# A change to a kernel

A Trainium2 kernel in raw Bass. Each change is traced through the code before it is run; then its result is given, and at the end why.

## The inputs

From the reference program:

~~~python
D_MODEL = 1024
BATCH = 1
SEQ = 512
DEPTH = 2
HEAD_DIM = 64
N_Q_HEADS = 12
N_KV_HEADS_A = 4
N_MEM_HEADS = 4
N_MEM = 256
MIX_WIDTH = (N_Q_HEADS + N_MEM_HEADS) * HEAD_DIM
W_IN_A = (N_Q_HEADS + 2 * N_KV_HEADS_A + N_MEM_HEADS) * HEAD_DIM
W_IN_B = (3 * N_Q_HEADS + N_MEM_HEADS) * HEAD_DIM
WINDOW = 128
BLOCK = 128
GRID_W = 64
NA_ROWS_MAX = 8
NA_COLS = 16
D_FF = -(-8 * D_MODEL // (3 * 256)) * 256
N_LAYERS_A = (DEPTH + 1) // 2
N_LAYERS_B = DEPTH // 2
EPS = 1e-6
NEG_INF = -1e30
N_META = 16
D_CONV = 512
CONV_A_WIDTH = 3
DN_HEADS = 4
DN_HEAD_DIM = 128
DN_DIM = DN_HEADS * DN_HEAD_DIM
DN_CONV_WIDTH = 4
DN_CHUNK = 64
D_MIX = D_CONV + DN_DIM
IN_DIM = 3 * D_CONV + 4 * DN_DIM + 2 * DN_HEADS
SWA_HEADS = 16
SWA_KV_HEADS = 4
SWA_HEAD_DIM = 64
SWA_WINDOW = 128
SWA_BLOCK = 128
D_FF_2 = 2816
FFN_CONV_WIDTH = 3
N_EVEN = (DEPTH + 1) // 2
N_ODD = DEPTH // 2
_drawn_inputs = setup_inputs
def setup_inputs(seed=0):
    out = dict(first_inputs(seed))
    for name, value in second_inputs(seed + 1).items():
        if name != "x":
            out[name + "_2"] = value
    return out
def setup_inputs(seed=0):
    import zlib
    import numpy as np
    out = dict(_drawn_inputs(seed))
    spreads = {}
    factors = {'norm_mix': 3.776,
     'norm_mem': 8.0,
     'sink_a': 78.351,
     'dn_norm_w_2': 3.446,
     'swa_q_norm_w_2': 8.0,
     'swa_k_norm_w_2': 8.0,
     'swa_sinks_2': 8.0}
    for name, (base, spread) in spreads.items():
        noise = np.random.default_rng([zlib.crc32(name.encode()), seed]).standard_normal(out[name].shape)
        drawn = base * np.exp(spread * noise) if base else spread * noise
        out[name] = __import__('jax').numpy.asarray(drawn.astype(out[name].dtype))
    for name, factor in factors.items():
        out[name] = (out[name] * factor).astype(out[name].dtype)
    return out
~~~

## The kernel

This version passes the check below. Parts that the changes do not touch are left out, as marked.

~~~python
import math
from contextlib import ExitStack, contextmanager
import concourse.bass as bass
from concourse import mybir
P = 128
D = 1024
DT = D // P
META = 16
SEQ = 512
TOK = META + SEQ
HALF = TOK // 2
MEM = 256
HD = 64
FF_T = 2816 // P
FF_G = 2
FF_J = FF_T // FF_G
UP, DOWN = DT, FF_J
EPS = 1e-6
NEG = -1e30
RING = 2
BANK = 512
# ... lines 22 to 24 left out
RPB_R, RPB_C, GRID = 15, 31, 64
# ... lines 26 to 28 left out
class Stage:
    def __init__(self, kind, slab0, norm0, nh0, pair0, tile0, tn0, ffn0, blk=None, src=None, gain=None, after=None,
                 nf=None, nv=None, nt=None, blocks=None, bias=None, sink=None, qt=None, kt=None, group=None, y=None,
                 layer=None, conv=None, y2=None, what=None, n=None):
        self.kind, self.blk, self.layer = kind, blk, layer
        self.slab0, self.norm0, self.nh0, self.pair0 = slab0, norm0, nh0, pair0
        self.tile0, self.tn0, self.ffn0 = tile0, tn0, ffn0
        self.src, self.gain, self.after = src, gain, after
        self.nf, self.nv = nf, nv
# ... lines 38 to 43 stand in the diff
    kinds = []
    def slabs(n, size):
        kinds.extend([size] * n)
        c["slab"] += n
    def add(kind, **kw):
        out.append(Stage(kind, **{k + "0": v for k, v in c.items()}, **kw))
        return out[-1]
    def norm(src, gain, blk):
        after = "loads" if gain <= 1 else "final" if gain == 6 else "slabs"
# ... lines 53 to 76 left out
    a_blocks = [dict(q=META + P * b, nq=P, keys=[(META + P * max(b - 1, 0), P * (min(b + 1, 3) - max(b - 1, 0) + 1))],
                     chunks=[(P * i, P, max(b - 1, 0) + i) for i in range(min(b + 1, 3) - max(b - 1, 0) + 1)],
                     bias=P if b == 0 else 0) for b in range(4)]
    n_blocks = [dict(q=META + P * b, nq=P, keys=[(META, SEQ)], chunks=[(P * i, P, i) for i in range(4)],
                     bias=(RPB_R // 2 - 1 - 2 * b) * GRID) for b in range(4)]
# ... lines 82 to 84 left out
    for b in range(4):
        first = max(b - 1, 0)
        n = b - first + 1
        s_blocks.append(dict(q=META + P * b, nq=P, keys=[(META + P * first, P * n), (0, META)],
                             chunks=[(P * i, P, first + i) for i in range(n)] + [(P * n, META, 4)],
                             bias=P if b == 0 else 0))
# ... lines 91 to 109 left out
    tail(7, 2, 0, True)
    norm("x", 8, 2)
    proj(10, 2, 2)
    add("tn", what="qk", n=10)
# ... lines 114 to 119 stand in the diff
    pe = ["rows", "kk", "kq", "at"]
    dve = ["kc", "vc", "gb", "row", "dcol", "dlast", "dt", "dtm", "dl", "dlm", "a1", "a", "qk", "at",
           "x1", "x", "xt1", "xt"]
    act = ["erow", "edec", "elast", "edt", "edl"]
# ... lines 124 to 131 left out
def build(nc, d):
# ... lines 133 to 137 left out
    with ctx:
        def sb(name, shape, dt=f32):
            return ctx.enter_context(nc.sbuf_tensor(name, shape, dt))
        def sem(name):
            return ctx.enter_context(nc.semaphore(name))
        x = sb("x", [P, DT, TOK])
        h_hi = sb("h_hi", [P, DT, TOK], f32r)
        h_lo = sb("h_lo", [P, DT, TOK], f32r)
        raw = sb("raw", [P, RING, DOWN * P])
        w_hi = sb("w_hi", [P, RING, DOWN * P], f32r)
        w_lo = sb("w_lo", [P, RING, DOWN * P], f32r)
        cst = sb("cst", [P, d["consts"].shape[1]])
        ident, ones, halves, tri = (cst[:, i * P:(i + 1) * P] for i in range(4))
# ... lines 151 to 159 left out
        o += 2 * FF_T * 3
        a_taps = vec[:, o:o + 12].rearrange("p (j k) -> p j k", k=3)
        dn_taps = vec[:, o + 12:o + 60].rearrange("p (j k) -> p j k", k=4)
        dn_gain, q_gain, k_gain, eps_col = (vec[:, o + 60 + i:o + 61 + i] for i in range(4))
# ... lines 164 to 169 stand in the diff
            at = nc.sbuf_base
            sb(name, [P, words])
            used = [0]
            def place(tag, shape, dt=f32, at_word=None):
                if at_word is not None:
                    used[0] = at_word
                size = math.prod(shape[1:])
# ... lines 177 to 185 left out
        mem_in = big("mem_in", [P, DT, MEM], f32, 0)
# ... lines 187 to 190 left out
        conv_y = big("conv_y", [P, 4, TOK])
# ... lines 192 to 201 left out
        sq = small("sq", [P, 2, TOK], f32, 4096)
        rstd = small("rstd", [P, TOK])
        normed = small("normed", [P, 2, TOK])
# ... lines 205 to 208 left out
        root = small("root", [P, 2, TOK], f32, 4096 + 2 * TOK)
        normed_o = small("normed_o", [P, 2, TOK])
# ... lines 211 to 217 left out
        after_eq, before = (dn_cst[:, i * P:(i + 1) * P] for i in range(2))
# ... lines 219 to 227 left out
        ps = ctx.enter_context(nc.psum_tensor("ps", [P, 8 * BANK], f32))
        def bank(k):
            return ps[:, k * BANK:(k + 1) * BANK]
        def chunks(blk):
            return {0: [(0, 0, MEM)], 1: [(0, META, SEQ)], 2: [(0, 0, HALF), (BANK, HALF, HALF)]}[blk]
        def acc(s, blk):
            v = ps[:, s * 2 * BANK:(s + 1) * 2 * BANK]
            if blk == 2:
                return v.rearrange("p (c n) -> p c n", c=2)[:, :, 0:HALF]
            return v[:, 0:chunks(blk)[0][2]]
        def halves_of(t, blk):
            return t.rearrange("p (c n) -> p c n", c=2) if blk == 2 else t
        def span(blk):
            return slice(chunks(blk)[0][1], chunks(blk)[-1][1] + chunks(blk)[-1][2])
        def quad(k, n):
            return ps[:, k * BANK:k * BANK + DN_H * n].rearrange("p (h n) -> p h n", h=DN_H)
        def tn_segments(st):
            return {"l2": (qkv, [(0, 4, float(P) ** -0.5), (4, 4, 1.0)], 1.0),
                    "qk": (qk, [(0, 8, q_gain), (8, 2, k_gain)], 1.0 / HD),
                    "head": (qkv, [(8, 4, dn_gain)], 1.0 / P)}[st.what]
        loaded = sem("loaded")
        raw_full = [sem(f"raw_full{s}") for s in range(RING)]
# ... lines 250 to 256 stand in the diff
        pt_done, pt_ready, pv_done, inv_ready, rec_ready = (
            sem(n) for n in ("pt_done", "pt_ready", "pv_done", "inv_ready", "rec_ready"))
        y_moved, y_ready, y_hi_ready, y_lo_ready = (sem(n) for n in ("y_moved", "y_ready", "y_hi_ready", "y_lo_ready"))
        alibi_full, rpb_full, rpb_masked = sem("alibi_full"), sem("rpb_full"), sem("rpb_masked")
        silu_ready, prod_ready, act_hi_ready, act_ready = (
            sem(n) for n in ("silu_ready", "prod_ready", "act_hi_ready", "act_ready"))
        padded_zero, gate_ready, tap_done, conv_ready = (
            sem(n) for n in ("padded_zero", "gate_ready", "tap_done", "conv_ready"))
# ... lines 265 to 271 stand in the diff
        n_dn0, n_dn = delta_steps(META), delta_steps(P)
        def peeled(loop, n, body):
            body(0)
            if n > 1:
                with loop(1, n) as i:
                    body(i)
# ... lines 278 to 309 left out
        def counted(value):
            return not isinstance(value, int) or value >= 1
        block = ctx.enter_context(nc.Block())
        @block.sync
        def _(sp):
# ... lines 315 to 328 left out
            def stream(upto):
                nonlocal at
                upto = min(upto, n_slabs)
                while at < upto:
                    size = kinds[at]
                    end = at
                    while end < upto and kinds[end] == size:
                        end += 2
                    src, first, q0 = d["slabs8" if size == UP else "slabs11"], seen[size], at // 2
                    if at == 0:
                        for s in range(RING):
                            load_slabs(0, s, size, src, s)
                        at, seen[size] = at + 2, seen[size] + 2
                        continue
                    with sp.Fori(0, (end - at) // 2) as i:
                        for s in range(RING):
                            load_slabs(i + q0, s, size, src, 2 * i + first + s)
                    seen[size] += end - at
                    at = end
# ... lines 348 to 387 left out
        def _(pool):
# ... lines 389 to 393 left out
            def stream(upto):
                nonlocal at
                upto = min(upto, n_slabs)
                while at < upto:
                    size, end = kinds[at], at
                    while end < upto and kinds[end] == size:
                        end += 2
                    q0 = at // 2
                    with pool.Fori(0, (end - at) // 2) as i:
                        for s in range(RING):
                            split_lo(i + q0, s, size)
                    at = end
            def attend(st):
                nb = len(st.blocks)
                t = slice(0, TOK) if st.bias == "band" else slice(META, TOK)
                def split(hi, lo, src, done):
                    nc.gpsimd.tensor_copy(hi, src).then_inc(hi_staged, 1)
                    pool.wait_ge(hi_staged, done)
                    return nc.gpsimd.tensor_tensor(lo, src, hi.bitcast(f32), ALU.subtract)
# ... lines 413 to 470 left out
                if st.nt > 2:
                    with pool.Fori(2, st.nt) as i:
                        tile(i)
                for b in range(nb - 3, nb):
# ... lines 475 to 481 stand in the diff
                    attend(st)
            stream(n_slabs)
        @block.scalar
        def _(act):
            def split_hi(q, s, size=UP):
                if isinstance(q, int) and 2 * q + s >= n_slabs:
                    return
                act.wait_ge(raw_full[s], 16 * q + 16)
# ... lines 490 to 513 stand in the diff
                    act.wait_ge(normed_ready, DT * st.nh0 + k + 1)
                    nc.scalar.activation(h_hi[:, k, t], normed[:, k % 2, t], ACT.Copy).then_inc(h_hi_ready, 1)
            def attend(st):
                off = 1 if st.sink is None else 0
# ... lines 518 to 553 left out
                def step(p):
# ... lines 555 to 574 left out
            def ffn(st):
                g0 = st.ffn0 * FF_T
                for g in range(FF_G):
                    q0 = (st.slab0 + g * (2 * FF_J + DT)) // 2
                    def body(j, ahead):
                        done = j + g0 + g * FF_J
                        split_hi(j + q0 + 1, 0, ahead)
                        if st.conv:
                            c0 = done - 2 * FF_T
                            act.wait_ge(pe_done, 2 * (j + q0) + 1)
                            act.wait_ge(padded_zero, st.ffn0 + 1)
                            nc.scalar.activation(halves_of(padded[:, 0, 3:3 + TOK], 2), acc(0, 2), ACT.Copy)\
                                .then_inc(acc_free[0], 1)
                            act.wait_ge(conv_ready, c0 + 1)
                            act.wait_ge(prod_ready, done)
                            nc.scalar.activation(silu_g[:, :], conv[:, 0, :], ACT.Silu).then_inc(silu_ready, 1)
                        else:
                            act.wait_ge(pe_done, 2 * (j + q0) + 1)
                            if not isinstance(done, int) or done >= 1:
                                act.wait_ge(prod_ready, done)
                            nc.scalar.activation(silu_g[:, span(st.blk)], acc(0, st.blk), ACT.Silu)\
                                .then_inc(acc_free[0], 1)
                        split_hi(j + q0 + 1, 1, ahead)
                    body(0, UP)
# ... lines 599 to 609 stand in the diff
                with act.Fori(0, 6) as i:
                    for s in range(RING):
                        split_hi(i + (q0 + 7), s)
                    for s in range(RING):
                        act.wait_ge(ev_conv, 2 * i + s + 1)
                        nc.scalar.activation(qkv[:, 2 * i + s, :], conv[:, s, :], ACT.Silu).then_inc(ev_silu, 1)
                with act.Fori(0, 2) as i:
                    for s in range(RING):
                        split_hi(i + (q0 + 13), s)
                    for s in range(RING):
                        act.wait_ge(pe_done, 2 * (i + q0 + 12) + s + 1)
                        nc.scalar.activation(halves_of(zed[:, 2 * i + s, :], 2), acc(s, 2), ACT.Silu)\
                            .then_inc(acc_free[s], 1)
                act.wait_ge(ba_dve, 4)
                nc.scalar.activation(dn_s[:, 1, :, :], ba[:, :, 0:DN_H], ACT.Exp, scale=-1.0).then_inc(ba_act, 1)
                nc.scalar.activation(dn_s[:, 3, :, :], dn_s[:, 2, :, :], ACT.Exp).then_inc(ba_act, 1)
                nc.scalar.activation(ea[:, :], a_log, ACT.Exp).then_inc(ba_act, 1)
                act.wait_ge(ba_act, 2)
                nc.scalar.activation(dn_s[:, 3, :, :], dn_s[:, 3, :, :], ACT.Ln, bias=1.0).then_inc(ba_act, 1)
            def tile_norm(st):
                buf, segs, scale = tn_segments(st)
                done = st.tn0
                for start, n, _ in segs:
                    def body(i):
                        for s in range(RING):
                            nc.scalar.activation(sq[:, s, :], buf[:, 2 * i + s + start, :], ACT.Square)\
                                .then_inc(tn_sq, 1)
                        for s in range(RING):
                            j = 2 * i + s + done
# ... lines 639 to 646 stand in the diff
                        for s in range(RING):
                            act.wait_ge(acc_free[s], st.slab0 // 2)
                    if st.what == "head":
                        act.wait_ge(d_dve, dn_prev(2, 5))
                    peeled(act.Fori, n // 2, body)
                    done += n
            def delta():
                def chunk(c, n):
# ... lines 655 to 658 left out
                    nc.scalar.activation(erow[:, :, 0:n], row[:, :, 0:n], ACT.Exp).then_inc(d_act, 1)
                    nc.scalar.activation(edec[0:n, :], dcol[0:n, :], ACT.Exp).then_inc(d_act, 1)
# ... lines 661 to 665 left out
                    for s in levels:
                        need(1, ("z", s))
                        nc.scalar.activation(z_m[0:n, :, 0:n], quad(4, n)[0:n], ACT.Copy).then_inc(d_act, 1)
                    need(1, "vn")
                    nc.scalar.activation(v_new[0:n, :, :], quad(5, P)[0:n], ACT.Copy).then_inc(d_act, 1)
# ... lines 671 to 676 left out
            for st in stages:
                if st.kind == "norm":
                    norm(st)
                elif st.kind == "memkv":
                    split_ahead(st.slab0 // 2, 4)
# ... lines 682 to 688 stand in the diff
                    ffn(st)
                elif st.kind == "even":
                    even(st)
                elif st.kind == "tn":
# ... lines 693 to 696 left out
        def _(pe):
            def begin(q, s):
                pe.wait_ge(lo_done, 2 * q + s + 1)
                if not isinstance(q, int) or q >= 1:
                    pe.wait_ge(acc_free[s], q)
            def slab(q, s, blk, nb=UP, hi=h_hi, lo=h_lo):
                begin(q, s)
                for k in range(nb):
                    wk = slice(k * P, (k + 1) * P)
# ... lines 706 to 710 left out
                last.then_inc(pe_done, 1)
            def slab_tokens(q, s, toks):
                begin(q, s)
                for j, (t0, n) in enumerate(toks):
                    out = ps[0:n, s * 2 * BANK + j * P:s * 2 * BANK + (j + 1) * P]
                    for k in range(DT):
                        wk = slice(k * P, (k + 1) * P)
                        for w, a in ((w_hi, h_hi), (w_hi, h_lo), (w_lo, h_hi)):
                            last = nc.tensor.matmul(out, a[:, k, t0:t0 + n], w[:, s, wk],
# ... lines 720 to 749 stand in the diff
                    for s in range(RING):
                        slab_tokens(q0, s, toks)
                else:
                    with pe.Fori(0, st.nv // 2) as i:
                        for s in range(RING):
                            slab_tokens(i + q0, s, toks)
            def attend(st):
# ... lines 757 to 799 left out
                def step(p):
# ... lines 801 to 805 left out
                for s in range(RING):
                    pe.wait_ge(acc_free[s], st.slab0 // 2)
# ... lines 808 to 811 left out
                else:
                    over_pairs(pe.Fori, st, step)
                last = last_pair(st)
                values(last.back(1))
# ... lines 816 to 830 stand in the diff
                    for k in range(DT):
                        for w, a in ((w_ba_hi, h_hi), (w_ba_hi, h_lo), (w_ba_lo, h_hi)):
                            last = nc.tensor.matmul(bank(4)[0:n, 8 * c:8 * c + 8], a[:, k, t0:t0 + n], w[:, k, :],
                                                    start=(k == 0 and w is w_ba_hi and a is h_hi),
                                                    stop=(k == DT - 1 and w is w_ba_lo))
                last.then_inc(ba_done, 1)
            def tile_norm(st):
                buf, segs, _ = tn_segments(st)
                done = st.tn0
# ... lines 840 to 851 left out
            def delta():
# ... lines 853 to 901 left out
            for st in stages:
# ... lines 903 to 906 left out
                elif st.kind == "proj":
                    proj(st)
                elif st.kind == "att":
# ... lines 910 to 916 stand in the diff
                elif st.kind == "ffn":
                    ffn(st)
                elif st.kind == "even":
# ... lines 920 to 925 left out
        def _(dve):
# ... lines 927 to 932 left out
            def loop(first, end):
                settle()
                with dve.Fori(first, end) as i:
                    yield i
                    settle()
            def wait(sem_, value):
                settle()
                dve.wait_ge(sem_, value)
            def stt(*a, **kw):
                settle()
                busy[0] = True
                return nc.vector.scalar_tensor_tensor(*a, **kw)
            def tt(*a, **kw):
                settle()
                busy[0] = True
                return nc.vector.tensor_tensor(*a, **kw)
# ... lines 949 to 952 left out
            def copy(*a, **kw):
                settle()
                busy[0] = True
                return nc.vector.tensor_copy(*a, **kw)
            def recip(*a, **kw):
                settle()
                busy[0] = True
                return nc.vector.reciprocal(*a, **kw)
# ... lines 961 to 964 left out
            def fill(*a, **kw):
                settle()
                busy[0] = True
# ... lines 968 to 978 stand in the diff
                    if st.src == "final":
# ... lines 980 to 996 stand in the diff
                    for s in range(RING):
                        ended(q, s)
                        copy(mk[:, layer, s, :], acc(s, 0)).then_inc(acc_free[s], 1)
                    for s in range(RING):
                        ended(q + 1, s)
                        copy(mv[:, layer, :, s * P:(s + 1) * P],
                                              acc(s, 0).rearrange("p (b n) -> p b n", b=2)).then_inc(acc_free[s], 1)
            def proj(st):
                q0 = st.slab0 // 2
                with loop(0, st.nf // 2) as i:
                    for s in range(RING):
                        ended(i + q0, s)
                        copy(halves_of(qk[:, 2 * i + s, span(st.blk)], st.blk), acc(s, st.blk))\
                            .then_inc(acc_free[s], 1)
# ... lines 1011 to 1027 left out
            def attend(st):
                scale = HD ** -0.5
                def bias(p):
                    c = p.c
                    if st.bias in ("alibi", "rpb"):
                        return bias_sb[:, p.tile_slot, :, c["bias"]:c["bias"] + p.n]
# ... lines 1034 to 1056 left out
                def invert(p):
# ... lines 1058 to 1060 left out
                    recip(p_inv[0:p.nq, p.slot, :], p_sum[0:p.nq, p.slot, :]).then_inc(inv_ready, 1)
                def normalise(p):
                    wait(y_moved, p.count + 1)
                    y = y_sb[:, p.slot, 0:p.nq]
                    tt(y, y, bank(6 + p.slot)[:, P:P + p.nq], ALU.mult).then_inc(y_ready, 1)
                def step(p):
# ... lines 1067 to 1069 left out
                    if p.back(2).exists:
                        normalise(p.back(2))
                over_pairs(loop, st, step)
                last = last_pair(st)
# ... lines 1074 to 1089 stand in the diff
                    def body(j):
                        done = j + st.ffn0 * FF_T + g * FF_J
                        if st.conv:
                            c0 = done - 2 * FF_T
                            layer = st.ffn0 - 2
                            wait(acc_free[0], j + q0 + 1)
                            w = [ffn_taps[:, layer, j + g * FF_J, k:k + 1] for k in range(3)]
                            ts(conv[:, 0, :], padded[:, 0, 3:3 + TOK], w[2], None, ALU.mult)\
                                .then_inc(tap_done, 1)
                            wait(tap_done, 2 * c0 + 1)
                            stt(conv[:, 0, :], padded[:, 0, 2:2 + TOK], w[1], conv[:, 0, :],
                                                           ALU.mult, ALU.add).then_inc(tap_done, 1)
                            wait(tap_done, 2 * c0 + 2)
                            stt(conv[:, 0, :], padded[:, 0, 1:1 + TOK], w[0], conv[:, 0, :],
                                                           ALU.mult, ALU.add).then_inc(conv_ready, 1)
                            wait(silu_ready, c0 + 1)
                        else:
                            wait(acc_free[0], j + q0 + 1)
                        ended(j + q0, 1)
                        tt(halves_of(prod[:, t], st.blk), halves_of(silu_g[:, t], st.blk),
                                                acc(1, st.blk), ALU.mult).then_inc(acc_free[1], 1)
                        wait(acc_free[1], j + q0 + 1)
                        copy(act_hi[:, j, t], prod[:, t]).then_inc(prod_ready, 1)
                        wait(prod_ready, done + 1)
                        tt(act_lo[:, j, t], prod[:, t], act_hi[:, j, t].bitcast(f32),
                                                ALU.subtract).then_inc(act_ready, 1)
                    wait(pe_done, 2 * q0)
                    if st.conv:
# ... lines 1118 to 1129 stand in the diff
                    k = n - 1 - j
                    sh = slice(3 - j, 3 - j + TOK)
                    if j == 0:
                        ins = ts(out, src[:, sh], w[k], None, ALU.mult)
                    else:
                        wait(sem_, first + j)
                        ins = stt(out, src[:, sh], w[k], out, ALU.mult, ALU.add)
                    if j < n - 1:
                        ins.then_inc(sem_, 1)
# ... lines 1139 to 1144 stand in the diff
                wait(ba_dve, 1)
                tt(w_ba_lo[:, :, :], w_ba[:, :, :], w_ba_hi[:, :, :].bitcast(f32), ALU.subtract)\
                    .then_inc(ba_dve, 1)
                wait(padded_zero, 2)
                with loop(0, 4) as i:
                    ended(i + q0, 0)
                    copy(halves_of(prod[:, :], 2), acc(0, 2)).then_inc(acc_free[0], 1)
                    wait(acc_free[0], i + q0 + 1)
                    ended(i + q0, 1)
                    tt(halves_of(padded[:, 0, 3:3 + TOK], 2), halves_of(prod[:, :], 2), acc(1, 2),
                                            ALU.mult).then_inc(acc_free[1], 1)
                    wait(acc_free[1], i + q0 + 1)
# ... lines 1157 to 1184 left out
                wait(head_step, 2)
# ... lines 1186 to 1188 left out
                stt(dn_s[:, 3, :, :], dn_s[:, 0, :, :], 0.0, dn_s[:, 3, :, :], ALU.max,
                                               ALU.add).then_inc(head_step, 1)
                ts(dn_s[:, 1, :, :], dn_s[:, 1, :, :], 1.0, None, ALU.add).then_inc(head_step, 1)
                wait(head_step, 4)
                stt(gate[:, :, :], dn_s[:, 3, :, :], -1.0,
                                               ea[:, :].unsqueeze(1).to_broadcast([P, 5, DN_H]), ALU.mult, ALU.mult)\
                    .then_inc(head_step, 1)
                recip(beta[:, :, :], dn_s[:, 1, :, :]).then_inc(head_step, 1)
                wait(head_step, 6)
            def tile_norm(st):
# ... lines 1199 to 1232 stand in the diff
                    t0 = 0 if isinstance(c, int) else P * c + (META - P)
                    def need(which, name):
                        wait((None, d_pe, d_dve, d_act)[which], dn_at(which, c, name))
# ... lines 1236 to 1245 left out
                    copy(kc[:, :, 0:n], qkv[:, 4:8, tok]).then_inc(d_dve, 1)
# ... lines 1247 to 1299 left out
                wait(tn_out, 8)
# ... lines 1301 to 1306 left out
            for st in stages:
                if st.kind == "norm":
                    norm(st)
                elif st.kind == "memkv":
                    memkv(st)
                elif st.kind == "proj":
                    proj(st)
# ... lines 1314 to 1320 stand in the diff
                    even(st)
                elif st.kind == "tn":
                    tile_norm(st)
                elif st.kind == "delta":
# ... lines 1325 to 1371 left out
    for layer in range(2):
# ... lines 1373 to 1419 left out
~~~

## The check

Each version is built for the chip and then run in the instruction-level simulator with its race detector on. The run must end, and the outputs must be finite and agree with the reference within bounds. A version can fail by a data race, a semaphore race, a deadlock, NaN or inf, wrong values, a read of memory that it has not written, or a refusal by the build. The simulator fills memory that was never written with NaN and refuses most reads of bytes that still belong to an earlier tile.

## Change 1, to the kernel above

~~~diff
--- before.py
+++ after.py
@@ -38,6 +38,7 @@
         self.nt, self.blocks, self.bias, self.sink = nt, blocks, bias, sink
         self.qt, self.kt, self.group, self.y = qt, kt, group, y
         self.conv, self.y2, self.what, self.n = conv, y2, what, n
+        self.next_norm = None
 def plan():
     out = []
     c = dict(slab=0, norm=0, nh=0, pair=0, tile=0, tn=0, ffn=0)
@@ -114,6 +115,9 @@
     c["tn"] += 10
     att(nt=8, blocks=s_blocks, bias="band", sink=1, qt=0, kt=8, group=4, y=0, layer=3)
     tail(9, 2, 1, True)
+    for a, b in zip(out, out[1:]):
+        if b.kind == "norm" and b.after == "slabs":
+            a.next_norm = b
     return out, kinds
 def delta_steps(n):
     levels = [s for s in range(1, LEVELS) if (1 << s) < n]
@@ -164,6 +168,7 @@
         rows = sb("rows", [P, 12 + 16 + 8])
         sinks = [rows[:, 0:12], rows[:, 12:28]]
         a_log, dt_bias = rows[:, 28:32], rows[:, 32:36]
+        sq_sum = sb("sq_sum", [P, TOK])
         mk = sb("mk", [P, 2, 2, MEM])
         mv = sb("mv", [P, 2, 2, 2 * P])
         def region(name, words):
@@ -250,7 +255,8 @@
         hi_done, lo_done, pe_done = sem("hi_done"), sem("lo_done"), sem("pe_done")
         acc_free = [sem(f"acc_free{s}") for s in range(RING)]
         x_done = sem("x_done")
-        sq_ready, ssq_done, std_ready, rstd_ready = (sem(n) for n in ("sq_ready", "ssq_done", "std_ready", "rstd_ready"))
+        sq_ready, sq_added, ssq_done, ln_ready, rstd_ready = (
+            sem(n) for n in ("sq_ready", "sq_added", "ssq_done", "ln_ready", "rstd_ready"))
         normed_ready, h_hi_ready, h_ready = (sem(n) for n in ("normed_ready", "h_hi_ready", "h_ready"))
         hi_staged, qk_staged, v_staged, s_done, s_read, max_ready, p_ready = (
             sem(n) for n in ("hi_staged", "qk_staged", "v_staged", "s_done", "s_read", "max_ready", "p_ready"))
@@ -265,7 +271,8 @@
         ev_in, ev_tap, ev_conv, ev_silu = (sem(n) for n in ("ev_in", "ev_tap", "ev_conv", "ev_silu"))
         ba_done, ba_dve, ba_act = sem("ba_done"), sem("ba_dve"), sem("ba_act")
         tn_sq, tn_ms, tn_rt, tn_r, tn_out = (sem(n) for n in ("tn_sq", "tn_ms", "tn_rt", "tn_r", "tn_out"))
-        head_step, y2_ready = sem("head_step"), sem("y2_ready")
+        head_step, head_ready, head_hi, head_lo, gated_hi, gated_lo = (
+            sem(n) for n in ("head_step", "head_ready", "head_hi", "head_lo", "gated_hi", "gated_lo"))
         d_pe, d_dve, d_act = sem("d_pe"), sem("d_dve"), sem("d_act")
         stored = sem("stored")
         N_LOADS = 9
@@ -475,7 +482,36 @@
                     y_lo(st.nt - 2, b)
                 for b in range(nb):
                     y_lo(st.nt - 1, b)
+            def norm_lo(st):
+                stream(st.slab0 + 2)
+                t = span(st.blk)
+                for k in range(DT):
+                    pool.wait_ge(h_hi_ready, DT * st.nh0 + k + 1)
+                    nc.gpsimd.tensor_tensor(h_lo[:, k, t], normed[:, k % 2, t], h_hi[:, k, t].bitcast(f32),
+                                            ALU.subtract).then_inc(h_ready, 1)
+            def gated_split(st):
+                pool.wait_ge(ba_done, 1)
+                for s in range(RING):
+                    pool.wait_ge(acc_free[s], st.slab0 // 2)
+                for m in range(4):
+                    nc.gpsimd.tensor_copy(h_hi[:, m, :], conv_y[:, m, :]).then_inc(gated_hi, 1)
+                    pool.wait_ge(gated_hi, m + 1)
+                    nc.gpsimd.tensor_tensor(h_lo[:, m, :], conv_y[:, m, :], h_hi[:, m, :].bitcast(f32),
+                                            ALU.subtract).then_inc(gated_lo, 1)
+            def head_split():
+                for j in range(4):
+                    pool.wait_ge(head_hi, j + 1)
+                    nc.gpsimd.tensor_tensor(h_lo[:, 4 + j, :], normed_o[:, j % 2, :],
+                                            h_hi[:, 4 + j, :].bitcast(f32), ALU.subtract).then_inc(head_lo, 1)
             for st in stages:
+                if st.kind == "norm" and st.src != "final":
+                    norm_lo(st)
+                if st.kind == "delta":
+                    stream(st.slab0)
+                    gated_split(st)
+                    stream(st.slab0 + 2)
+                if st.kind == "tn" and st.what == "head":
+                    head_split()
                 if st.kind == "proj":
                     stream(st.slab0 + st.nf + st.nv)
                 if st.kind == "att":
@@ -490,24 +526,31 @@
                 if not (isinstance(q, int) and q == 0):
                     act.wait_ge(pe_done, 2 * q + s - 1)
                 nc.scalar.activation(w_hi[:, s, 0:size * P], raw[:, s, 0:size * P], ACT.Copy).then_inc(hi_done, 1)
-            def split_ahead(q0, n):
+            def square(st, k, s):
+                n = DT * st.norm0 + k
+                if counted(n - 1):
+                    act.wait_ge(sq_added, n - 1)
+                src, t = mem_in if st.src == "mem" else x, span(st.blk)
+                nc.scalar.activation(sq[:, s, t], src[:, k, t], ACT.Square).then_inc(sq_ready, 1)
+            def split_ahead(q0, n, size=UP, squares=None):
                 with act.Fori(0, n) as i:
                     for s in range(RING):
-                        split_hi(i + (q0 + 1), s)
+                        split_hi(i + (q0 + 1), s, size)
+                        if squares:
+                            act.wait_ge(acc_free[s], i + (q0 + 1))
+                            square(squares, 2 * i + s, s)
             def norm(st):
-                src = mem_in if st.src == "mem" else x
                 t = span(st.blk)
-                for k in range(DT):
-                    if st.after == "slabs":
-                        act.wait_ge(acc_free[k % 2], (st.slab0 - DT + k) // 2 + 1)
-                    if st.after == "final":
-                        act.wait_ge(x_done, k + 1)
-                    if k >= 2:
-                        act.wait_ge(ssq_done, DT * st.norm0 + k - 1)
-                    nc.scalar.activation(sq[:, k % 2, t], src[:, k, t], ACT.Square).then_inc(sq_ready, 1)
-                act.wait_ge(ssq_done, DT * (st.norm0 + 1))
-                nc.scalar.activation(halves_of(rstd[:, t], st.blk), acc(2, st.blk), ACT.Sqrt, scale=1.0 / D,
-                                     bias=eps_col).then_inc(std_ready, 1)
+                if st.after != "slabs":
+                    for k in range(DT):
+                        if st.after == "final":
+                            act.wait_ge(x_done, k + 1)
+                        square(st, k, k % 2)
+                act.wait_ge(ssq_done, st.norm0 + 1)
+                nc.scalar.activation(halves_of(rstd[:, t], st.blk), acc(2, st.blk), ACT.Ln, scale=1.0 / D,
+                                     bias=eps_col).then_inc(ln_ready, 1)
+                act.wait_ge(ln_ready, st.norm0 + 1)
+                nc.scalar.activation(rstd[:, t], rstd[:, t], ACT.Exp, scale=-0.5).then_inc(rstd_ready, 1)
                 if st.src == "final":
                     return
                 for k in range(DT):
@@ -599,11 +642,13 @@
                     with act.Fori(1, FF_J - 1) as j:
                         body(j, UP)
                     body(FF_J - 1, DOWN)
-                    with act.Fori(0, DT // 2 - 1) as j:
-                        for s in range(RING):
-                            split_hi(j + q0 + FF_J + 1, s, DOWN)
+                    squares = st.next_norm if g == FF_G - 1 else None
+                    split_ahead(q0 + FF_J, DT // 2 - 1, DOWN, squares)
                     for s in range(RING):
                         split_hi(q0 + FF_J + DT // 2, s)
+                        if squares:
+                            act.wait_ge(acc_free[s], q0 + FF_J + DT // 2)
+                            square(squares, DT - RING + s, s)
             def even(st):
                 q0 = st.slab0 // 2
                 split_ahead(q0, 6)
@@ -639,8 +684,16 @@
                             act.wait_ge(tn_ms, j + 1)
                             if not isinstance(j, int) or j >= 2:
                                 act.wait_ge(tn_out, j - 1)
-                            nc.scalar.activation(halves_of(root[:, s, :], 2), acc(2 + s, 2), ACT.Sqrt, scale=scale,
+                            nc.scalar.activation(halves_of(root[:, s, :], 2), acc(2 + s, 2), ACT.Ln, scale=scale,
                                                  bias=eps_col).then_inc(tn_rt, 1)
+                        for s in range(RING):
+                            act.wait_ge(tn_rt, 2 * i + s + done + 1)
+                            nc.scalar.activation(root[:, s, :], root[:, s, :], ACT.Exp, scale=-0.5).then_inc(tn_r, 1)
+                        if st.what == "head":
+                            for s in range(RING):
+                                act.wait_ge(head_ready, 2 * i + s + 1)
+                                nc.scalar.activation(h_hi[:, 4 + 2 * i + s, :], normed_o[:, s, :], ACT.Copy)\
+                                    .then_inc(head_hi, 1)
                     if st.what == "l2":
                         act.wait_ge(ev_silu, 12)
                     if st.what == "qk":
@@ -682,7 +735,7 @@
                 elif st.kind == "proj":
                     split_ahead(st.slab0 // 2, (st.nf + st.nv) // 2)
                 elif st.kind == "out":
-                    split_ahead(st.slab0 // 2, DT // 2)
+                    split_ahead(st.slab0 // 2, DT // 2, squares=st.next_norm)
                 elif st.kind == "att":
                     attend(st)
                 elif st.kind == "ffn":
@@ -720,30 +773,44 @@
                                                     start=(k == 0 and w is w_hi and a is h_hi),
                                                     stop=(k == DT - 1 and w is w_lo))
                 last.then_inc(pe_done, 1)
+            def first_slabs(q, blk, nh0):
+                for s in range(RING):
+                    begin(q, s)
+                for k in range(DT):
+                    pe.wait_ge(h_ready, DT * (nh0 - 1) + k + 1)
+                    wk = slice(k * P, (k + 1) * P)
+                    for s in range(RING):
+                        for w, a in ((w_hi, h_hi), (w_hi, h_lo), (w_lo, h_hi)):
+                            for po, to, n in chunks(blk):
+                                last = nc.tensor.matmul(
+                                    ps[:, s * 2 * BANK + po:s * 2 * BANK + po + n], w[:, s, wk], a[:, k, to:to + n],
+                                    start=(k == 0 and w is w_hi and a is h_hi), stop=(k == DT - 1 and w is w_lo))
+                        if k == DT - 1:
+                            last.then_inc(pe_done, 1)
             def many(q0, n, blk, **kw):
                 with pe.Fori(0, n) as i:
                     for s in range(RING):
                         slab(i + q0, s, blk, **kw)
             def norm(st):
-                for k in range(DT):
-                    pe.wait_ge(sq_ready, DT * st.norm0 + k + 1)
-                    if k == 0 and st.norm0:
-                        pe.wait_ge(std_ready, st.norm0)
-                    for po, to, n in chunks(st.blk):
-                        last = nc.tensor.matmul(ps[:, 4 * BANK + po:4 * BANK + po + n], ones, sq[:, k % 2, to:to + n],
-                                                start=(k == 0), stop=(k == DT - 1))
-                    last.then_inc(ssq_done, 1)
+                pe.wait_ge(sq_added, DT * (st.norm0 + 1))
+                if st.norm0:
+                    pe.wait_ge(ln_ready, st.norm0)
+                for po, to, n in chunks(st.blk):
+                    last = nc.tensor.matmul(ps[:, 4 * BANK + po:4 * BANK + po + n], ones, sq_sum[:, to:to + n],
+                                            start=True, stop=True)
+                last.then_inc(ssq_done, 1)
             def memkv(st):
-                pe.wait_ge(h_ready, DT * st.nh0)
                 for layer in range(2):
                     q = st.slab0 // 2 + 2 * layer
-                    for s in range(RING):
+                    if layer == 0:
+                        first_slabs(q, 0, st.nh0)
+                    for s in range(RING * (layer == 1)):
                         slab(q, s, 0)
                     for s in range(RING):
                         slab_tokens(q + 1, s, [(0, P), (P, P)])
             def proj(st):
-                pe.wait_ge(h_ready, DT * st.nh0)
-                many(st.slab0 // 2, st.nf // 2, st.blk)
+                first_slabs(st.slab0 // 2, st.blk, st.nh0)
+                many(st.slab0 // 2 + 1, st.nf // 2 - 1, st.blk)
                 toks = [(META + P * b, P) for b in range(4)] + [(0, META)] * (st.blk == 2)
                 q0 = (st.slab0 + st.nf) // 2
                 if st.nv == 2:
@@ -816,15 +883,16 @@
                 turn(last)
                 values(last)
             def ffn(st):
-                pe.wait_ge(h_ready, DT * st.nh0)
                 for g in range(FF_G):
                     q0 = (st.slab0 + g * (2 * FF_J + DT)) // 2
-                    many(q0, FF_J, st.blk)
+                    if g == 0:
+                        first_slabs(q0, st.blk, st.nh0)
+                    many(q0 + (g == 0), FF_J - (g == 0), st.blk)
                     pe.wait_ge(act_ready, st.ffn0 * FF_T + (g + 1) * FF_J)
                     many(q0 + FF_J, DT // 2, st.blk, nb=DOWN, hi=act_hi, lo=act_lo)
             def even(st):
-                pe.wait_ge(h_ready, DT * st.nh0)
-                many(st.slab0 // 2, 14, 2)
+                first_slabs(st.slab0 // 2, 2, st.nh0)
+                many(st.slab0 // 2 + 1, 13, 2)
                 pe.wait_ge(ba_dve, 2)
                 for c in range(5):
                     n, t0 = (META, 0) if c == 0 else (P, META + P * (c - 1))
@@ -910,7 +978,8 @@
                     attend(st)
                 elif st.kind == "out":
                     if st.y2:
-                        pe.wait_ge(y2_ready, 1)
+                        pe.wait_ge(gated_lo, 4)
+                        pe.wait_ge(head_lo, 4)
                     else:
                         pe.wait_ge(y_lo_ready, st.pair0)
                     many(st.slab0 // 2, DT // 2, st.blk)
@@ -968,11 +1037,21 @@
                 return nc.vector.memset(*a, **kw)
             def ended(q, s):
                 wait(pe_done, 2 * q + s + 1)
+            def clear_sum(st):
+                if st.norm0:
+                    wait(ssq_done, st.norm0)
+                fill(sq_sum[:, span(st.blk)], 0.0)
+            def add_square(st, k, s):
+                t = span(st.blk)
+                wait(sq_ready, DT * st.norm0 + k + 1)
+                tt(sq_sum[:, t], sq_sum[:, t], sq[:, s, t], ALU.add).then_inc(sq_added, 1)
             def norm(st):
                 src = mem_in if st.src == "mem" else x
                 t = span(st.blk)
-                wait(std_ready, st.norm0 + 1)
-                recip(rstd[:, t], rstd[:, t]).then_inc(rstd_ready, 1)
+                if st.after != "slabs":
+                    clear_sum(st)
+                    for k in range(DT):
+                        add_square(st, k, k % 2)
                 wait(rstd_ready, st.norm0 + 1)
                 for k in range(DT):
                     g = gains[:, st.gain, k:k + 1]
@@ -980,17 +1059,10 @@
                         stt(x[:, k, t], x[:, k, t], g, rstd[:, t], ALU.mult, ALU.mult)\
                             .then_inc(x_done, 1)
                         continue
-                    stt(normed[:, k % 2, t], src[:, k, t], g, rstd[:, t], ALU.mult,
-                                                   ALU.mult).then_inc(normed_ready, 1)
-                    if k:
-                        norm_lo(st, k - 1)
-                if st.src != "final":
-                    norm_lo(st, DT - 1)
-            def norm_lo(st, k):
-                t = span(st.blk)
-                wait(h_hi_ready, DT * st.nh0 + k + 1)
-                tt(h_lo[:, k, t], normed[:, k % 2, t], h_hi[:, k, t].bitcast(f32), ALU.subtract)\
-                    .then_inc(h_ready, 1)
+                    if k >= 2:
+                        wait(h_ready, DT * st.nh0 + k - 1)
+                    stt(normed[:, k % 2, t], src[:, k, t], g, rstd[:, t], ALU.mult, ALU.mult)\
+                        .then_inc(normed_ready, 1)
             def memkv(st):
                 for layer in range(2):
                     q = st.slab0 // 2 + 2 * layer
@@ -1074,16 +1146,21 @@
                 invert(last)
                 normalise(last.back(1))
                 normalise(last)
-            def residual(q0, blk):
+            def residual(q0, blk, squares):
+                if squares:
+                    clear_sum(squares)
                 with loop(0, DT // 2) as i:
                     for s in range(RING):
                         ended(i + q0, s)
                         m = 2 * i + s
                         xm = halves_of(x[:, m, span(blk)], blk)
                         tt(xm, xm, acc(s, blk), ALU.add).then_inc(acc_free[s], 1)
+                        if squares:
+                            add_square(squares, m, s)
             def ffn(st):
                 t = span(st.blk)
                 if st.conv:
+                    wait(h_ready, DT * st.nh0)
                     fill(padded[:, 0, 0:3], 0.0).then_inc(padded_zero, 1)
                 for g in range(FF_G):
                     q0 = (st.slab0 + g * (2 * FF_J + DT)) // 2
@@ -1118,12 +1195,7 @@
                         wait(padded_zero, st.ffn0 + 1)
                     with loop(0, FF_J) as j:
                         body(j)
-                    qd = q0 + FF_J
-                    with loop(0, DT // 2) as i:
-                        for s in range(RING):
-                            ended(i + qd, s)
-                            xm = halves_of(x[:, 2 * i + s, t], st.blk)
-                            tt(xm, xm, acc(s, st.blk), ALU.add).then_inc(acc_free[s], 1)
+                    residual(q0 + FF_J, st.blk, st.next_norm if g == FF_G - 1 else None)
             def taps(out, src, w, sem_, first):
                 n = len(w)
                 for j in range(n):
@@ -1139,6 +1211,7 @@
                 return ins
             def even(st):
                 q0 = st.slab0 // 2
+                wait(h_ready, DT * st.nh0)
                 for s in range(RING):
                     fill(padded[:, s, 0:3], 0.0).then_inc(padded_zero, 1)
                 copy(w_ba_hi[:, :, :], w_ba[:, :, :]).then_inc(ba_dve, 1)
@@ -1199,34 +1272,26 @@
                 buf, segs, _ = tn_segments(st)
                 done = st.tn0
                 for start, n, gain in segs:
-                    with loop(0, n // 2) as i:
+                    def body(i):
                         for s in range(RING):
                             j = 2 * i + s + done
-                            wait(tn_rt, j + 1)
-                            recip(root[:, s, :], root[:, s, :]).then_inc(tn_r, 1)
                             wait(tn_r, j + 1)
                             tile = buf[:, 2 * i + s + start, :]
                             if st.what != "head":
                                 stt(tile, tile, gain, root[:, s, :], ALU.mult, ALU.mult)\
                                     .then_inc(tn_out, 1)
                                 continue
-                            step = 3 * (2 * i + s) + 6
-                            stt(normed_o[:, s, :], tile, gain, root[:, s, :], ALU.mult,
-                                                           ALU.mult).then_inc(head_step, 1)
-                            wait(head_step, step + 1)
+                            wait(head_lo, 2 * i + s - 1) if not isinstance(i, int) else None
+                            stt(normed_o[:, s, :], tile, gain, root[:, s, :], ALU.mult, ALU.mult)\
+                                .then_inc(tn_out, 1)
                             tt(normed_o[:, s, :], normed_o[:, s, :], zed[:, 2 * i + s, :],
-                                                    ALU.mult).then_inc(head_step, 1)
-                            wait(head_step, step + 2)
-                            split(2 * i + s + 4, normed_o[:, s, :], step + 2).then_inc(tn_out, 1)
+                               ALU.mult).then_inc(head_ready, 1)
+                    if st.what == "head":
+                        peeled(loop, n // 2, body)
+                    else:
+                        with loop(0, n // 2) as i:
+                            body(i)
                     done += n
-                if st.what == "head":
-                    for m in range(4):
-                        last = split(m, conv_y[:, m, :], 18 + m)
-                    last.then_inc(y2_ready, 1)
-            def split(m, src, step):
-                copy(h_hi[:, m, :], src).then_inc(head_step, 1)
-                wait(head_step, step + 1)
-                return tt(h_lo[:, m, :], src, h_hi[:, m, :].bitcast(f32), ALU.subtract)
             def delta():
                 def chunk(c, n):
                     levels = delta_steps(n)[0]
@@ -1314,7 +1379,7 @@
                 elif st.kind == "att":
                     attend(st)
                 elif st.kind == "out":
-                    residual(st.slab0 // 2, st.blk)
+                    residual(st.slab0 // 2, st.blk, st.next_norm)
                 elif st.kind == "ffn":
                     ffn(st)
                 elif st.kind == "even":
~~~

### Trace

1. Hunks in order.
- `Stage`/`plan`: `next_norm` is set on a stage followed by a norm with `after == "slabs"`.
- Buffers: `sq_sum` [P, TOK], 2112 bytes per partition. Semaphores: `sq_added`, `ln_ready`, `head_ready`, `head_hi`, `head_lo`, `gated_hi`, `gated_lo` come; `std_ready`, `y2_ready` go.
- Pool: `norm_lo`, `gated_split`, `head_split`, with `stream` calls placed before them.
- Scalar: `square`, `split_ahead` with squares, Ln then Exp in place of Sqrt, and the head's `h_hi` copies.
- TensorE: `first_slabs` (banks 0 to 3), one `ones` matmul per chunk of each norm (banks 4, 5), new waits before `out`.
- Vector: `clear_sum`, `add_square`, `residual` shared with ffn, reciprocals gone, `head_step` stops at 6.

2. Can `square` overwrite a live `sq` slot? It waits `sq_added >= n - 1`, n = `DT * st.norm0 + k`. For norm0 = 0: k = 0 and 1 skip by `counted`; k = 2 waits 1, so add 0 on slot 0 is over; k = 7 waits 6, so add 5 on slot 1 is over. For norm0 = 1, k = 0 waits 7, so add 6 of the earlier norm is over. Slots are safe.

3. Do squares read finished `x`? In `out`, pass i, slot s waits `acc_free[s] >= i + q0 + 1`. `tt(xm, xm, acc(s, blk), ALU.add).then_inc(acc_free[s], 1)` raises it to exactly that for slab q0 + i. In ffn the loop runs i = 0..2 with base q0 + FF_J, giving k = 0..5; the tail waits `q0 + FF_J + DT // 2` and squares k = 6, 7. All eight tiles are covered once, the g = 0 residual gets `None`, and g = 1 gets the norm.

4. Is there a cycle? Scalar does `split_hi(i+q0+1, 0)` (needs slab (q0+i, 0) done), waits Vector's residual, squares, then does slot 1. Vector, after residual (i, 0), waits that square before residual (i, 1). TensorE's slab (q0+i, 1) needs a w split made in the previous trip. At i = 0 it was split before this loop began. No edge returns, and the last trip splits the next stage's first pair before its squares.

5. Is the running sum ordered? `clear_sum` waits `ssq_done >= norm0`, so the earlier norm's matmul has read `sq_sum`. Add k reads what add k-1 wrote, on one engine; where `norm` itself squares, `sq_ready` k+1 vouches only for add k-2. The Trainium skill warns that the pipeline flush after a Vector op does not make such a read safe. What closes it there must be `settle()`, called at the head of `wait`, `tt`, `stt` and `loop`. Its body is left out, so this is a remaining doubt. The same applies to the head's in-place `tt(normed_o...)`, which lost its `wait(head_step, step + 1)`.

6. TensorE norm: `sq_added >= DT * (norm0 + 1)` means eight adds; `ln_ready >= norm0` means banks 4 and 5 were read. Widths are 256, 512, or 264 twice, each within a bank. Ln reads `acc(2)` after `ssq_done`, Exp waits `ln_ready`, Vector waits `rstd_ready`. Value: exp(-0.5·ln(ss/D + eps)) is the reciprocal root; eps keeps the argument positive. For the norm after the mid-program final one, the new Ln on `rstd` needs all adds, which Vector issues behind its scaling of x. That order closes the overwrite.

7. `first_slabs`: slot 0 uses banks 0 and 1, slot 1 banks 2 and 3. `start` is true only at k = 0, first pair of operands, once per bank. So interleaving the slots clears no other group's bits. `h_ready >= DT*(nh0-1)+k+1` matches the norm's count, since the next stage's nh0 is one larger. `pe_done` rises for slot 0 then slot 1. `many` then takes one pair fewer (13 for even, FF_J - 1 for g = 0); in memkv `range(RING * (layer == 1))` skips layer 0.

8. Does Pool supply the first pair in time? `norm_lo` begins with `stream(st.slab0 + 2)`, which also streams the rest of the previous stage. Its hi halves come from a split that Scalar issues before this norm, which does not depend on this norm. Even's remaining slabs come from `stream(st.slab0)` at delta, and no Pool wait lies between. `first_slabs` therefore has both lo halves before Pool starts `h_lo`.

9. `normed` slots: Vector at k >= 2 waits `h_ready >= DT*nh0 + k - 1`, so Pool finished k - 2; k = 7 waits 6 past the base. Pool still reads tiles 6 and 7 when Vector leaves `norm`. What may Vector overwrite then? memkv and proj start on `ended`, behind all `h_ready`. Conv ffn and even, whose first act is a fill of `padded`, both gained `wait(h_ready, DT * st.nh0)`. Plain ffn writes after `pe_done`. That hole is closed.

10. Early `sq` writes and aliasing: `sq` sits at word 4096 of its region. In `out`, attention is over, because TensorE waited `y_lo_ready` for every pair, or `head_lo` and `gated_lo`. In the ffn's down half, `act_hi` and `act_lo` are still being read by TensorE. Their placement is in left-out lines, so overlap with `sq` cannot be checked. `prod` and `silu_g` are dead by `act_ready`.

11. `gated_split` overwrites `h_hi`/`h_lo` tiles 0 to 3. `ba_done >= 1` sits on the last matmul reading h, and matmuls complete in program order by the Trainium skill. `acc_free[s] >= slab0 // 2` needs every even slab evicted; the `conv_y` writes precede the qkv evictions in Vector's order. hi then lo are separated by `gated_hi >= m + 1`. Pool touches SBUF only, with operand types already used in `attend`.

12. Head, i = 0: Scalar writes Ln, waits `tn_rt`, Exp incs `tn_r`; Vector writes `normed_o`, incs `tn_out`, multiplies, incs `head_ready` 1, 2; Scalar copies to `h_hi` 4, 5; Pool subtracts, `head_lo` 1, 2. i = 1: Vector waits `head_lo` 1 for s = 0 and 2 for s = 1; Scalar waits `tn_out` j - 1 before reusing root. `peeled` makes the first i an int, so that wait is dropped there only. Nobody waits in a circle. `out` needs `gated_lo` 4 and `head_lo` 4, both reached. `tn_out` still rises four times.

13. Space grows about 2 KiB; the total cannot be formed from printed lines. Five more semaphores net is small against the 256 on the core, of which some are reserved.

14. Weighing: every printed hand-off has a matching count. The riskiest new access is Vector reusing memory that aliases `normed` while Pool reads it, closed by `wait(h_ready, DT * st.nh0)`. The doubts are the unseen `settle()` behind `sq_sum` and the placement of `sq` beside the ffn buffers; either would show as a data race. The forecast is a pass.

Verdict before the run: it passes the check (chance of passing: 77 in 100).

### Result

The version failed with a data race.

~~~text
RaceCondition: Single-core race (core 0)
WRITE(normed_o_78) without proper synchronization with prior op READ(normed_o_78) which is Pool instruction #424, but this WRITE is only synchronized with Pool instructions through #413.
Prior Instruction I-1608 :  PL TensorTensor wait:S[head_hi]>=1 out=[dt.float32r@h_lo_set+2112:[[4224, 128], [1, 528]]] in=[dt.float32@normed_o_78_set:[[1056, 128], [1, 528]], dt.float32@h_hi_set+2112:[[4224, 128], [1, 528]]] op=AluOpType.subtract  update:S[head_lo]++1
Current Instruction I-15343 : DVE TensorScalarPtr wait:S[tn_r]>=11 out=[dt.float32@normed_o_78_set:[[1056, 128], [1, 528]]] in=[dt.float32@qkv_54_set+5280:[[6336, 128], [1, 528]], dt.float32@vec_set+272:[[276, 128], [1, 1]], dt.float32@root_77_set:[[1056, 128], [1, 528]]] op0=AluOpType.mult reverse0=False op1=AluOpType.mult reverse1=False apply_transpose=False is_tensor_scalar_addr=False is_scalar_tensor_tensor=True is_tensor_tensor_scan=False negate_second_output=False  update:S[tn_out]++1
~~~

## Trying a fix

The message reports Vector's head multiply writing slot 0 of `normed_o` while Pool's subtract #424 may still read it. Vector is ordered only through Pool #413. Pool's output `h_lo_set+2112` is tile 4, so j = 0. Vector's `qkv_54_set+5280` is tile 10, so i = 1, s = 0. There `wait(head_lo, 2 * i + s - 1)` should ask for 1, yet the instruction carries only `tn_r>=11`, the wait before it. The added condition `if not isinstance(i, int) else None` dropped it: the one-trip loop over 1 to 2 likely yields a plain int. A repair must choose by the count, not the type of `i`. `counted` does so: -1 and 0 skip, 1 and 2 wait. Other printed type tests also compare the value.

~~~diff
--- before.py
+++ after.py
@@ -1282,5 +1282,6 @@
                                     .then_inc(tn_out, 1)
                                 continue
-                            wait(head_lo, 2 * i + s - 1) if not isinstance(i, int) else None
+                            if counted(2 * i + s - 1):
+                                wait(head_lo, 2 * i + s - 1)
                             stt(normed_o[:, s, :], tile, gain, root[:, s, :], ALU.mult, ALU.mult)\
                                 .then_inc(tn_out, 1)
~~~

Slot 0 now waits `head_lo` 1 and slot 1 waits 2, whether `i` is an int or a loop value. Each count follows Pool's read, which itself follows Scalar's copy through `head_hi`. Both counts come from the first pair, so no circle forms. What remains is the code behind this point, among it two `out` stages, their squares, and the conv ffn, whose buffers beside `sq` are placed in left-out lines. Similar stages ran earlier, so a pass is more likely. Chance of passing: 78 in 100.

The patched version passed the check.

The pass confirms the cause: `counted` and the old condition differ only for an integer `i` of at least 1, so the second trip's index was a plain int. The patch cures the fault and gives up nothing of the change. It was not run on a chip. "Other printed type tests also compare the value" is false: `t0 = 0 if isinstance(c, int) else P * c + (META - P)` tests type alone, but guards no wait.

## Why change 1 failed

The deciding rule is in the Trainium skill's architecture overview: engines run in parallel and are ordered only by semaphores. A chip would be harmed too, since Vector may overwrite bytes Pool has yet to subtract, spoiling `h_lo`. In the original kernel Vector did the split itself, so no Pool reader of `normed_o` existed.

The trace in hindsight. Step 12 went wrong: "`peeled` makes the first i an int, so that wait is dropped there only." It assumed that an index yielded by `loop(1, n)` is never an integer, and then counted `head_lo` waits of 1 and 2 that were not emitted. The printed lines do not state what the builder's loop yields for a single trip, but neighbouring guards drop a wait by value: `counted`, `if not isinstance(j, int) or j >= 2`, and `begin`'s `q >= 1`. Among the printed wait guards, the new line alone treats every integer as the first trip, which should have kept the question open. Step 14's "every printed hand-off has a matching count" rests on the same mistake and is false. Step 4's clause that the last trip "splits the next stage's first pair before its squares" is also false for slot 1: `split_ahead` calls `split_hi` and `square` slot by slot, so the split of slot 1 follows the square of slot 0. For the same reason step 8's "does not depend on this norm" is false where squares are passed to `split_ahead`. The waits there are for the residual and earlier adds on Vector, whose slabs are already split, so neither slip makes a circle or bears on the failure.

The two doubts weighed in step 14, `settle()` behind `sq_sum` and the placement of `sq`, are not faults on this evidence: the patched version has the same lines and the race detector accepts them. That says nothing of a chip.

To carry over. When a wait is skipped for integer loop indices, check the value at which it becomes needed, above all where a peeled loop leaves a single trip that may be given a constant index. When a buffer's reader moves to another engine, find the emitted waits that order each later write after that engine's read, whether directly or through a third engine.
